# A change to a kernel

A Trainium2 kernel in Tile. Each change is traced through the code before it is run; then its result is given, and at the end why.

## The inputs

From the reference program:

~~~python
D_MODEL = 1024
BATCH = 1
SEQ = 1024
DEPTH = 1
GRID_W = 64
CTX_LEN = 256
EPS = 1e-6
CONV_W = 4
N_BRANCH = 3
S5_WIDTH = D_MODEL // 2
S5_GROUP = 16
S5_GROUPS = S5_WIDTH // S5_GROUP
S5_STATE = 64
M2_HEAD_DIM = 64
M2_INNER = D_MODEL
M2_HEADS = M2_INNER // M2_HEAD_DIM
M2_GROUPS = 4
M2_HPG = M2_HEADS // M2_GROUPS
M2_STATE = 64
M2_CHUNK = 128
M2_CONV_DIM = M2_INNER + 2 * M2_GROUPS * M2_STATE
LRU_WIDTH = D_MODEL // 2
LRU_BLOCKS = 8
LRU_BLOCK = LRU_WIDTH // LRU_BLOCKS
LRU_C = 8.0
N_EXPERTS = 16
CAPACITY = 2
D_EXPERT = D_MODEL
D_IN = S5_WIDTH + M2_INNER + M2_CONV_DIM + 2 * M2_HEADS + 2 * LRU_WIDTH + N_BRANCH * D_MODEL
kernel_name = 'hybrid_s5_ssd_rglru_ecmoe_diffusion'
~~~

The reference program's inputs, by name, type and shape:

~~~text
x: float32 [1, 1024, 1024]
c: float32 [1, 1024]
ctx: float32 [1, 256, 1024]
c_ctx: float32 [1024]
w_mod: float32 [1, 1024, 6144]
b_mod: float32 [1, 6144]
norm1_g: float32 [1, 1024]
norm2_g: float32 [1, 1024]
w_in: float32 [1, 1024, 7200]
s5_lam_re: float32 [1, 2, 32, 64]
s5_lam_im: float32 [1, 2, 32, 64]
s5_log_step: float32 [1, 2, 32]
s5_b_re: float32 [1, 2, 32, 64, 16]
s5_b_im: float32 [1, 2, 32, 64, 16]
s5_c_re: float32 [1, 2, 32, 16, 64]
s5_c_im: float32 [1, 2, 32, 16, 64]
s5_d: float32 [1, 512]
s5_w_glu: float32 [1, 512, 2048]
m2_conv_w: float32 [1, 4, 1536]
m2_conv_b: float32 [1, 1536]
m2_dt_bias: float32 [1, 2, 16]
m2_a_log: float32 [1, 2, 16]
m2_d: float32 [1, 16]
m2_norm_g: float32 [1, 1024]
m2_w_out: float32 [1, 1024, 1024]
lru_conv_w: float32 [1, 4, 512]
lru_conv_b: float32 [1, 512]
lru_w_a: float32 [1, 2, 8, 64, 64]
lru_b_a: float32 [1, 2, 512]
lru_w_x: float32 [1, 2, 8, 64, 64]
lru_b_x: float32 [1, 2, 512]
lru_lam: float32 [1, 2, 512]
lru_w_out: float32 [1, 512, 1024]
w_o: float32 [1, 1024, 1024]
moe_w_router: float32 [1, 1024, 16]
moe_w1: float32 [1, 16, 1024, 1024]
moe_w3: float32 [1, 16, 1024, 1024]
moe_w2: float32 [1, 16, 1024, 1024]
final_norm_g: float32 [1024]
~~~

## The kernel

This version passes the check below. Parts that the changes do not touch are left out, as marked.

~~~python
import math
from contextlib import ExitStack
import concourse.bass as bass
import concourse.tile as tile
from concourse import mybir
from concourse._compat import with_exitstack
F32 = mybir.dt.float32
F32R = mybir.dt.float32r
U32 = mybir.dt.uint32
I32 = mybir.dt.int32
AF = mybir.ActivationFunctionType
ALU = mybir.AluOpType
AX = mybir.AxisListType
PSUM = bass.MemoryType.PSUM
DRAM = bass.MemoryType.DRAM
P = 128
D = 1024
KC = 8
S = 1024
SC = 256
ST = S + SC
EPS = 1e-6
WPRI = 1500
T5B = 7
ERAW = 26
# ... lines 26 to 33 left out
OFF_U, OFF_Z, OFF_XBC, OFF_DT, OFF_XL, OFF_GL, OFF_G = 0, 512, 1536, 3072, 3104, 3616, 4128
def dap(t, off, dims):
    return bass.AP(tensor=t.tensor, offset=t.offset + off, ap=[list(d) for d in dims])
@with_exitstack
def backbone(ctx: ExitStack, tc: tile.TileContext, I, out, dbg=None, stop=None):
    nc = tc.nc
    V, A, G, T, Y = nc.vector, nc.scalar, nc.gpsimd, nc.tensor, nc.sync
    def emit(name, t, dt=F32):
        if dbg is None:
            return
        shape = tuple(t.shape)
        o = nc.dram_tensor("dbg_" + name, shape, dt, kind="ExternalOutput").ap()
        Y.dma_start(o, t)
        dbg.append("dbg_" + name)
    cp = ctx.enter_context(tc.tile_pool(name="const", bufs=1))
    dr = ctx.enter_context(tc.tile_pool(name="dram", bufs=1, space=DRAM))
    wstack = ctx.enter_context(ExitStack())
    wp = wstack.enter_context(tc.tile_pool(name="wp", bufs=2))
    psstack = ctx.enter_context(ExitStack())
    psp = psstack.enter_context(tc.tile_pool(name="psp", bufs=1, space=PSUM, reuse_waits="tile"))
    bankh = [lambda nm: psp.tile([P, 512], F32, tag="b", name=nm, bufs=5)]
    def bank(name):
        return bankh[0](name)
    def pbank(name):
        return psp.tile([P, 512], F32, tag="pp", name=name, bufs=3)
    ident = cp.tile([P, P], F32, name="ident")
    jp = cp.tile([P, P], F32, name="jp")
    G.iota(jp, pattern=[[1, P]], base=0, channel_multiplier=-1, allow_small_or_imprecise_dtypes=True)
    V.tensor_scalar(ident, jp, 0.0, None, op0=ALU.is_equal)
    mle = cp.tile([P, P], F32, name="mle")
    V.tensor_scalar(mle, jp, 0.0, None, op0=ALU.is_ge)
    mge = cp.tile([P, P], F32, name="mge")
    V.tensor_scalar(mge, jp, 0.0, None, op0=ALU.is_le)
    ones = cp.tile([P, P], F32, name="ones")
# ... lines 68 to 70 left out
    hstack = ExitStack()
    hp = hstack.enter_context(tc.tile_pool(name="hp", bufs=1))
    hxh = hp.tile([P, KC, S], F32R, name="hxh")
    hxl = hp.tile([P, KC, S], F32R, name="hxl")
    cstack = ExitStack()
    hcp = cstack.enter_context(tc.tile_pool(name="hcp", bufs=1, reuse_waits="tile"))
    hch = hcp.tile([P, KC, SC], F32R, name="hch")
    hcl = hcp.tile([P, KC, SC], F32R, name="hcl")
    pcols = cp.tile([P, P], F32, name="pcols")
    ccols = cp.tile([P, 64], F32, name="ccols")
    with tc.tile_pool(name="pq", bufs=1, reuse_waits="tile") as pq:
        prow = pq.tile([P, P], F32, name="prow")
        PC = {}
        at = 0
        G.memset(prow, 0.0)
        for nm, src, n in (("b_mod", I["b_mod"], 48), ("n1g", I["norm1_g"], 8), ("m2g", I["m2_norm_g"], 8),
                           ("m2cb", I["m2_conv_b"], 12), ("lcb", I["lru_conv_b"], 4),                            ("lba", I["lru_b_a"], 8), ("lbx", I["lru_b_x"], 8), ("llam", I["lru_lam"], 8)):
# ... lines 88 to 98 left out
    def pc(nm, k):
        return pcols[:, PC[nm] + k:PC[nm] + k + 1]
    with tc.tile_pool(name="p0", bufs=1, reuse_waits="tile") as p0:
# ... lines 102 to 104 left out
        scc = cp.tile([P, KC, 2], F32, name="scc")
# ... lines 106 to 109 left out
        for i in range(10):
            xt = p0.tile([P, D], F32, tag="xt", name=f"xt{i}", bufs=5)
            src = I["x"] if i < 8 else I["ctx"]
# ... lines 113 to 137 left out
        for j in range(KC):
            wm = p0.tile([P, 2048], F32, tag="wm", name=f"wm{j}", bufs=2)
# ... lines 140 to 142 left out
        mrow = p0.tile([2, 2048], F32, tag="wm", name="mrow", bufs=2)
# ... lines 144 to 166 left out
    def load_w(src, ld, col, m, nk, nm):
        with tc.high_priority(offset=WPRI):
            raw = wp.tile([P, nk, m], F32, tag="raw", name="raw_" + nm, bufs=3)
            Y.dma_start(raw, dap(src, col, [[ld, P], [P * ld, nk], [1, m]]))
            hi = wp.tile([P, nk, m], F32R, tag="whi", name="whi_" + nm, bufs=2)
            lo = wp.tile([P, nk, m], F32R, tag="wlo", name="wlo_" + nm, bufs=2)
            A.copy(hi, raw)
            V.tensor_sub(lo, raw, hi.bitcast(F32))
        return hi, lo
    def mm3(ps, wh, wl, xh, xl, nk, first=True, last=True):
        for k in range(nk):
            T.matmul(ps, wh(k), xh(k), start=(first and k == 0), stop=False)
            T.matmul(ps, wh(k), xl(k), start=False, stop=False)
            T.matmul(ps, wl(k), xh(k), start=False, stop=(last and k == nk - 1))
    def proj(col, m, joint, nm, evac):
        hi, lo = load_w(I["w_in"], 7200, col, m, KC, nm)
        chunks = [(0, 512, hxh, hxl, 0), (512, 512, hxh, hxl, 512)]
        if joint:
            chunks.append((1024, 256, hch, hcl, 0))
        for (t0, n, xh, xl, s0) in chunks:
            ps = pbank(f"pj_{nm}_{t0}")
            mm3(ps[:m, :n], lambda k: hi[:, k, :], lambda k: lo[:, k, :], lambda k: xh[:, k, s0:s0 + n], lambda k: xl[:, k, s0:s0 + n], KC)
            with tc.high_priority(offset=WPRI):
                evac(ps, t0, n)
    s5_dram = dr.tile([4, P, S], F32, name="s5_dram")
# ... lines 192 to 201 left out
    with tc.tile_pool(name="p1", bufs=1, reuse_waits="tile") as p1:
# ... lines 203 to 205 left out
        for e, nm in enumerate(("s5_lam_re", "s5_lam_im")):
# ... lines 207 to 217 left out
        V.tensor_scalar(a8, arai, 8.0, None, op0=ALU.mult)
# ... lines 219 to 255 left out
        if True:
# ... lines 257 to 270 left out
            lr, li = lam[:, 0], lam[:, 1]
# ... lines 272 to 311 left out
        def u_proj(ctile):
            u = p1.tile([P, 8, 160], F32, tag="ac", name=f"ush{ctile}", bufs=3)
            def ev(ps, t0, n):
# ... lines 315 to 324 left out
        def s5_tab(hb):
            ctile, half = divmod(hb, 2)
# ... lines 327 to 383 left out
            for jj in range(2):
                for e in range(2):
                    g = 2 * jj + e
                    lh = lambda h, q: cB[h, 2 * q, g0 + 2 * jj:g0 + 2 * jj + 2, :].rearrange("p g i -> p (g i)")
                    r = slice(32 * jj, 32 * jj + 32)
                    for q in range(2):
                        T.matmul(kf[r, e * 128:e * 128 + 128], lh(slice(0, 64), q), Gt[0:64, q, g, 0:128], start=(q == 0), stop=(q == 1))
                        T.matmul(kb[r, e * 144:e * 144 + 144], lh(slice(64, 128), q), Gt[64:128, q, g, :], start=(q == 0), stop=(q == 1))
            rsb = p1.tile([64, 240], F32, tag="rsb", name=f"rsb{hb}", bufs=2)
            for e in range(2):
                for o, src in ((slice(0, 112), kb[0:64, e * 144 + 32:e * 144 + 144]), (slice(112, 240), kf[0:64, e * 128:e * 128 + 128]),
                               (slice(112, 128), kb[0:64, e * 144:e * 144 + 16])):
                    if e == 0 and o.stop != 128:
                        V.tensor_scalar(rsb[:, o], src, par[:, 0:1], None, op0=ALU.mult)
                    else:
                        V.scalar_tensor_tensor(rsb[:, o], src, par[:, e:e + 1], rsb[:, o], op0=ALU.mult, op1=ALU.add)
            V.scalar_tensor_tensor(rsb[:, 112:128], eye16, d16[:, hb:hb + 1], rsb[:, 112:128], op0=ALU.mult, op1=ALU.add)
            Y.dma_start(rd[hb], rsb)
            M = p1.tile([P, 4, P], F32, tag="M", name=f"M{hb}", bufs=S5B["M"])
            for g in range(4):
                Y.dma_start(M[:, g, :], dap(rd[hb], g * 3840, [[16, 8], [240, 16], [1, P]]))
            st5[hb] = (co, si, rho, Pm, Gt, M)
        def s5_dat(hb):
            ctile, half = divmod(hb, 2)
            t5 = lambda nm, n=512: p1.tile([P, n], F32, tag="td", name=f"{nm}{hb}", bufs=5)
            co, si, rho, Pm, Gt, M = st5.pop(hb)
            U = p1.tile([P, 641], F32, tag="U", name=f"U{hb}", bufs=2)
            G.memset(U[:, 640:641], 0.0)
            Y.dma_start(U[:, 0:640], ud[hb])
            cx = bank(f"cx{hb}").rearrange("p (e g c) -> p e g c", e=4, g=4)
# ... lines 414 to 428 left out
            for e in range(2):
                vp = bank(f"vp{hb}_{e}").rearrange("p (g c) -> p g c", g=4)
# ... lines 431 to 433 left out
                vps.append(vp)
# ... lines 435 to 445 left out
            for e in range(2):
# ... lines 447 to 449 left out
                V.tensor_tensor_scan(w[0:64, :], rf[0:64, :], w[0:64, :], 0.0, op0=ALU.mult, op1=ALU.add)
                V.tensor_tensor_scan(w[64:128, ::-1], rf[64:128, ::-1], w[64:128, ::-1], 0.0, op0=ALU.mult, op1=ALU.add)
# ... lines 452 to 457 left out
            V.scalar_tensor_tensor(E2[1][:, 0:512], E2[1][:, 0:512], -1.0, tw[:, 0:512], op0=ALU.mult, op1=ALU.subtract)
            yp = bank(f"yp{hb}").rearrange("p (g c) -> p g c", g=4)
# ... lines 460 to 463 left out
            ys = p1.tile([P, 4, P], F32, tag="td", name=f"ys{hb}", bufs=5)
            A.copy(ys, yp)
            Y.dma_start(yd[hb], ys)
            if half == 1:
                yl = p1.tile([P, 8, P], F32, tag="ac", name=f"yl{ctile}", bufs=3)
                for g in range(8):
                    Y.dma_start(yl[16 * g:16 * g + 16], dap(yd[2 * ctile + g // 4], (g % 4) * P, [[512, 16], [16 * 512, 8], [1, P]]))
                yn = p1.tile([P, S], F32, tag="ac", name=f"yn{ctile}", bufs=3)
                A.activation(yn.rearrange("p (h t w) -> p t w h", h=2, t=8), yl.rearrange("p t (w h) -> p t w h", h=2), AF.Gelu_apprx_tanh)
                Y.dma_start(s5_dram[ctile], yn)
        def conv_proj(col, wcol, bias, nm, func, dst, tok=None):
            xp = p1.tile([P, 1286], F32, tag="xp", name="xp_" + nm, bufs=2)
            G.memset(xp[:, 0:2], 0.0)
            G.memset(xp[:, 1026:1029], 0.0)
            G.memset(xp[:, 1285:1286], 0.0)
            def ev(ps, t0, n):
                o = 2 + t0 if t0 < S else 1029
                A.copy(xp[:, o:o + n], ps[:, :n])
            proj(col, P, True, nm, ev)
            ac = p1.tile([P, 1283], F32, tag="ac", name="ac_" + nm, bufs=3)
            A.activation(ac, xp[:, 0:1283], AF.Identity, bias=bias, scale=wcol(0))
            for k in range(1, 4):
                V.scalar_tensor_tensor(ac, xp[:, k:k + 1283], wcol(k), ac, op0=ALU.mult, op1=ALU.add)
            if func is not None:
                A.activation(ac, ac, func)
            if tok is None:
# ... lines 490 to 494 left out
            for (c0, n) in ((8, 2), (0, 4), (4, 4)):
                tb = bank(f"xtb_{nm}{c0}")
                for q in range(n):
                    o = (c0 + q) * P if c0 < 8 else 1027 + q * P
                    T.transpose(tb[:, q * P:(q + 1) * P], ac[:, o:o + P], ident)
                ts_ = p1.tile([P, 512], F32, tag="td", name=f"ts_{nm}{c0}", bufs=5)
                A.copy(ts_[:, 0:n * P], tb[:, 0:n * P])
                if tok < 8:
                    o = dap(xed, c0 * P * 2048 + (tok // 2) * 512 + (tok % 2) * P, [[2048, P], [P * 2048, n], [1, P]])
                else:
                    o = dap(btd, c0 * P * 256 + (tok - 8) * P, [[256, P], [P * 256, n], [1, P]])
                Y.dma_start(o, ts_[:, 0:n * P].rearrange("p (c e) -> p c e", c=n))
        def xl_task(t):
            conv_proj(OFF_XL + t * P, lambda k: ccols[:, 48 + 4 * k + t:49 + 4 * k + t], pc("lcb", t), f"xl{t}", None, lambda ac: Y.dma_start(xcd[t], ac))
        def gl_task(t):
            def ev(ps, t0, n):
                gt = p1.tile([P, 512], F32, tag="td", name=f"gt{t}_{t0}", bufs=5)
                A.activation(gt, ps, AF.Gelu_apprx_tanh)
                Y.dma_start(gld[t][:, t0:t0 + n], gt)
            proj(OFF_GL + t * P, P, False, f"gl{t}", ev)
# ... lines 515 to 521 left out
        def xb_task(t):
            conv_proj(OFF_XBC + t * P, lambda k: ccols[:, 12 * k + t:12 * k + t + 1], pc("m2cb", t), f"xb{t}", AF.Silu, lambda ac: xb_store(t, ac), t)
        def dt_task():
            dtT = p1.tile([32, ST], F32, tag="ac", name="dtT", bufs=3)
            def dt_ev(ps, t0, n):
                A.activation(dtT[:, t0:t0 + n], ps[:32, :n], AF.Identity, bias=dtb)
            proj(OFF_DT, 32, True, "dt", dt_ev)
            pd = bank("pd")
# ... lines 530 to 538 left out
        for hb in range(8):
# ... lines 540 to 543 left out
            for _ in range(n):
                if tasks:
                    tasks.pop(0)()
        for t in tasks:
            t()
    if dbg is not None:
        emit("s5", s5_dram)
    cstack.close()
    def softplus(x, n, pool, nm):
        t = [pool.tile([P, n], F32, tag=f"sp{q}", name=f"sp{q}_{nm}", bufs=1) for q in range(3)]
        A.activation(t[0], x, AF.Abs)
        A.activation(t[0], t[0], AF.Exp, scale=-1.0)
        V.tensor_scalar(t[1], t[0], 2.0, None, op0=ALU.add)
        V.reciprocal(t[1], t[1])
        V.tensor_mul(t[0], t[0], t[1])
        V.tensor_mul(t[1], t[0], t[0])
        V.tensor_scalar(t[2], t[1], 1.0 / 15.0, None, op0=ALU.mult)
        for q in (13, 11, 9, 7, 5, 3):
            V.scalar_tensor_tensor(t[2], t[2], 1.0 / q, t[1], op0=ALU.add, op1=ALU.mult)
        V.scalar_tensor_tensor(t[2], t[2], 1.0, t[0], op0=ALU.add, op1=ALU.mult)
        V.tensor_scalar(t[1], x, 0.0, None, op0=ALU.max)
        V.scalar_tensor_tensor(x, t[2], 2.0, t[1], op0=ALU.mult, op1=ALU.add)
    lru_dram = dr.tile([4, P, S], F32, name="lru_dram")
    modd = dr.tile([4, D], F32, name="modd")
# ... lines 568 to 574 stand in the diff
        dtv = dt.rearrange("p (c d h) -> p c d h", c=10, d=2)
        arow = p2.tile([P, 32], F32, name="arow")
        Y.dma_start(arow, dap(I["m2_a_log"], 0, [[0, P], [1, 32]]))
        A.activation(arow, arow, AF.Exp)
        la = p2.tile(n3, F32, name="la")
        V.scalar_tensor_tensor(la.rearrange("p c d h -> p c (d h)"), dt.rearrange("p (c e) -> p c e", c=10), -1.0,
                               arow[:, None, :].to_broadcast([P, 10, 32]), op0=ALU.mult, op1=ALU.mult)
        lf = la.rearrange("p c d h -> p (c d h)")
        pA = bank("pA")
        T.matmul(pA[:, 0:320], mle, lf, start=True, stop=True)
        pT = bank("pT")
        T.matmul(pT[:, 0:320], ones, lf, start=True, stop=True)
        pB = bank("pB")
        T.matmul(pB[:, 0:320], mge, lf, start=True, stop=True)
        XA = p2.tile(n3, F32, name="XA")
        for d, pp_ in ((0, pA), (1, pB)):
            V.tensor_copy(XA[:, :, d], pp_[:, 0:320].rearrange("p (c d h) -> p c d h", c=10, d=2)[:, :, d])
        XL = p2.tile(n3, F32, name="XL")
        xlf = XL.rearrange("p c d h -> p (c d h)")
        V.tensor_scalar(xlf, dt, FMIN, None, op0=ALU.max)
        A.activation(xlf, xlf, AF.Ln)
        V.tensor_sub(XL, XA, XL)
        lim = p2.tile([P, 2, P], F32, name="lim")
        for d, m in enumerate((mle, mge)):
            V.tensor_scalar(lim[:, d], m, LHI - LLO, LLO, op0=ALU.mult, op1=ALU.add)
        At = p2.tile(n3, F32, name="At")
        V.tensor_copy(At.rearrange("p c d h -> p (c d h)"), pT[:, 0:320])
        dtd = p2.tile(n3, F32, name="dtd")
        V.tensor_sub(dtd, At, XA)
        V.tensor_scalar(dtd, dtd, 0.0, None, op0=ALU.min)
        A.activation(dtd, dtd, AF.Exp)
        V.tensor_mul(dtd, dtd, dtv)
        decS = p2.tile([P, 10, 16], F32, name="decS")
# ... lines 608 to 611 left out
        rw = p2.tile([32, S], F32, tag="Sn", name="rw", bufs=2)
        for h in range(2):
            pr_ = bank(f"prw{h}")
            for q in range(4):
                T.transpose(pr_[0:32, q * P:(q + 1) * P], XA[:, 4 * h + q].rearrange("p d h -> p (d h)"), ident)
            V.tensor_copy(rw[:, h * 512:(h + 1) * 512], pr_[0:32, :])
        for d in range(2):
            Y.dma_start(dap(rowsd, d * 4 * S, [[8 * S, 4], [S, 4], [1, S]]), rw[16 * d:16 * d + 16])
        Dc = p2.tile([P, 8], F32, name="Dc")
        for hh in range(2):
            Y.dma_start(Dc[64 * hh:64 * hh + 64, :], dap(I["m2_d"], hh, [[0, 64], [2, 8]]))
        ssum = p2.tile([P, S], F32, name="ssum")
        cf = lambda k: (8, 9)[k] if k < 2 else k - 2
        cb = lambda k: (9, 8)[k] if k < 2 else 9 - k
        def states():
            Sp = None
            v16 = lambda t: t.rearrange("p (h e) -> p h e", h=16)
# ... lines 629 to 635 stand in the diff
                    G.tensor_mul(v16(xd), v16(xk[:, 0:D]), dtd[:, c, d, :, None].to_broadcast([P, 16, 64]))
                    for g in range(4):
                        T.matmul(st[g // 2][64 * d:64 * d + 64, (g % 2) * 256:(g % 2 + 1) * 256],
                                 xk[:, D + 64 * g:D + 64 * g + 64], xd[:, 256 * g:256 * g + 256], start=True, stop=True)
                Sn = p2.tile([P, D], F32, tag="Sn", name=f"Sn{k}", bufs=2)
                if k > 0:
                    V.tensor_mul(v16(Sn), v16(Sp), decS[:, k, :, None].to_broadcast([P, 16, 64]))
                for q in range(2):
                    sl = slice(q * 512, (q + 1) * 512)
                    if k == 0:
                        V.tensor_copy(Sn[:, sl], st[q])
                    else:
                        V.tensor_add(Sn[:, sl], Sn[:, sl], st[q])
                if k > 0:
                    Y.dma_start(xed[cf(k + 1)][0:64, :, 256:512], Sn[0:64].rearrange("p (g e) -> p g e", g=4))
                    Y.dma_start(xed[cb(k + 1)][64:128, :, 256:512], Sn[64:128].rearrange("p (g e) -> p g e", g=4))
                Sp = Sn
# ... lines 653 to 667 stand in the diff
            xe = p2.tile([P, 512], F32, tag="xe", name=f"xe{g}{c}", bufs=3)
            Y.dma_start(xe, xed[c][:, g, :])
            bc_ = p2.tile([P, 2, P], F32, tag="bc", name=f"bc{g}{c}", bufs=3)
            Y.dma_start(bc_, bcd[g][:, :, q0:q0 + P])
            Bc, Cd = bc_[0:64, 0, :], bc_[:, 1, :]
            rowb = p2.tile([P, 2, 4, P], F32, tag="rowb", name=f"rowb{g}{c}", bufs=3)
            Y.dma_start(rowb.rearrange("p d h q -> p (d h) q"), dap(rowsd, g * 8 * S + q0, [[0, P], [S, 8], [1, P]]))
            dec = p2.tile([P, 4, P], F32, tag="dec", name=f"dec{g}{c}", bufs=2)
            for d in range(2):
                A.activation(dec[64 * d:64 * d + 64], rowb[64 * d:64 * d + 64, d], AF.Exp)
            pcb = bank(f"pcb{g}{c}")
            T.matmul(pcb[:, 0:P], Bc, Cd[0:64, :], start=True, stop=True)
            for d in range(2):
                for h in range(4):
                    V.scalar_tensor_tensor(rowb[:, d, h], rowb[:, d, h], XL[:, c, d, 4 * g + h:4 * g + h + 1], lim[:, d], op0=ALU.subtract, op1=ALU.min)
            A.activation(rowb, rowb, AF.Exp)
            G.tensor_add(rowb[:, 0], rowb[:, 0], rowb[:, 1])
            V.tensor_mul(rowb[:, 0], rowb[:, 0], pcb[:, None, 0:P].to_broadcast([P, 4, P]))
            G.tensor_mul(dec, dec, Cd[:, None, :].to_broadcast([P, 4, P]))
            if c % 4 == 0:
                for t in range(2):
                    yps[t] = bank(f"yps{g}{c}{t}")
            for t in range(2):
                for hh in range(2):
                    h = 2 * t + hh
                    o_ = yps[t][64 * hh:64 * hh + 64, (c % 4) * P:(c % 4 + 1) * P]
                    xh_ = xe[:, h * 64:(h + 1) * 64]
                    T.matmul(o_, xh_, rowb[:, 0, h], start=True, stop=False)
                    T.matmul(o_, xe[:, 256 + h * 64:256 + (h + 1) * 64], dec[:, h], start=False, stop=True)
            if c % 4 == 3:
                cs = slice((c // 4) * 512, (c // 4 + 1) * 512)
                xq = p2.tile([P, 2, 512], F32, tag="xq", name=f"xq{g}{c}", bufs=1)
                Y.dma_start(xq, xbcd[g][:, :, cs])
                zq = p2.tile([P, 2, 512], F32, tag="zq", name=f"zq{g}{c}", bufs=1)
                Y.dma_start(zq, szd[g][:, :, cs])
                for t in range(2):
                    tt = 2 * g + t
# ... lines 705 to 810 stand in the diff
                    Y.dma_start(lw[64 * hh:64 * hh + 64, e, :, 64 * hh:64 * hh + 64],
                                dap(I[nm], (2 * t + hh) * 4096, [[64, 64], [8 * 4096, 2], [1, 64]]))
            hs = None
            for d in range(2):
                r, ig = lt("lr"), lt("li")
                G.memset(r[:, 1024:1027], 0.0)
                G.memset(ig[:, 1024:1027], 0.0)
                for e, (dst, bn) in enumerate(((r, "lba"), (ig, "lbx"))):
                    for (t0, n) in ((0, 512), (512, 512), (1027, 256)):
                        ps = bank(f"lps{t}{d}{e}{t0}")
                        T.matmul(ps[:, :n], lw[:, e, d, :], xc[:, t0:t0 + n], start=True, stop=True)
                        A.activation(dst[:, t0:t0 + n], ps[:, :n], AF.Sigmoid, bias=pc(bn, 4 * d + t))
                a, q = lt("la"), lt("lq")
                A.activation(a, r, AF.Exp, scale=lsc[:, 0, 4 * d + t:4 * d + t + 1])
                A.activation(r, r, AF.Tanh, scale=lsc[:, 1, 4 * d + t:4 * d + t + 1])
                V.tensor_mul(q, a, a)
                V.scalar_tensor_tensor(q, q, 1.0, r, op0=ALU.add, op1=ALU.mult)
                A.activation(q, q, AF.Sqrt)
                V.tensor_mul(ig, ig, xc)
# ... lines 830 to 836 stand in the diff
                    V.tensor_tensor_scan(q[:, 0:S][:, ::-1], a[:, 0:S][:, ::-1], ig[:, 0:S][:, ::-1], q[:, 1027:1028], op0=ALU.mult, op1=ALU.add)
                    V.tensor_add(hs, hs, q[:, 0:S])
                    gl = a[:, 0:S]
# ... lines 840 to 859 stand in the diff
                for n in range(4):
                    mr = p3b.tile([P, 512], F32, tag="mr", name=f"mr{q}{n}", bufs=1)
                    r = slice(32 * n, 32 * n + 1)
# ... lines 863 to 882 stand in the diff
    rp = ctx.enter_context(tc.tile_pool(name="rp", bufs=1, reuse_waits="tile"))
    affT = rp.tile([16, S], F32, name="affT")
    def rstd_of(ssq, v):
        V.tensor_scalar(v[:, 0:1], ssq, 1.0 / D, EPS, op0=ALU.mult, op1=ALU.add)
        A.activation(v[:, 1:2], v[:, 0:1], AF.Sqrt)
        V.reciprocal(v[:, 2:3], v[:, 1:2])
        V.tensor_mul(v[:, 3:4], v[:, 2:3], v[:, 2:3])
        V.tensor_mul(v[:, 3:4], v[:, 3:4], v[:, 0:1])
        V.tensor_scalar(v[:, 3:4], v[:, 3:4], -0.5, 1.5, op0=ALU.mult, op1=ALU.add)
        V.tensor_mul(v[:, 2:3], v[:, 2:3], v[:, 3:4])
        return v[:, 2:3]
    with tc.tile_pool(name="p4", bufs=1, reuse_waits="tile") as p4:
        def split4(src, nm):
            raw = p4.tile([P, D], F32, tag="raw4", name="r_" + nm, bufs=3)
            Y.dma_start(raw, src)
            a = p4.tile([P, D], F32R, tag="hl4", name="h_" + nm, bufs=16)
            b = p4.tile([P, D], F32R, tag="hl4", name="l_" + nm, bufs=16)
            A.copy(a, raw)
            V.tensor_sub(b, raw, a.bitcast(F32))
            return a, b
        wo = []
        for k in range(KC):
            wo.append(split4(dap(I["w_o"], k * P * D, [[D, P], [1, D]]), f"wo{k}"))
        bc = {}
        for nm, r in (("m2", 0), ("m3", 1), ("m4", 2)):
            t = p4.tile([P, D], F32, name="bc_" + nm)
            Y.dma_start(t, dap(modd, r * D, [[0, P], [1, D]]))
            bc[nm] = t
        g2 = p4.tile([P, D], F32, tag="raw4", name="g2", bufs=3)
        Y.dma_start(g2, dap(I["norm2_g"], 0, [[0, P], [1, D]]))
        V.scalar_tensor_tensor(bc["m4"], bc["m4"], 1.0, g2, op0=ALU.add, op1=ALU.mult)
        wr = p4.tile([P, KC, 16], F32, name="wr")
        Y.dma_start(wr, dap(I["moe_w_router"], 0, [[16, P], [16 * P, KC], [1, 16]]))
        for i in range(8):
            xr = p4.tile([P, D], F32, tag="xr", name=f"xr{i}", bufs=2)
            xi = p4.tile([P, D], F32, tag="raw4", name=f"xi{i}", bufs=3)
            Y.dma_start(xi, dap(I["x"], i * P * D, [[D, P], [1, D]]))
            for n in range(2):
                ps = pbank(f"wo{i}{n}")
                sl = slice(n * 512, (n + 1) * 512)
                mm3(ps, lambda k: ms[k][0][:, i * P:(i + 1) * P], lambda k: ms[k][1][:, i * P:(i + 1) * P],
                    lambda k: wo[k][0][:, sl], lambda k: wo[k][1][:, sl], KC)
                with tc.high_priority(offset=200):
                    V.tensor_mul(xr[:, sl], ps, bc["m2"][:, sl])
# ... lines 927 to 930 left out
            A.activation(h2, xr, AF.Square, accum_out=v[:, 4:5])
# ... lines 932 to 936 left out
            for n in range(2):
                tb = bank(f"h2t{i}{n}")
# ... lines 939 to 941 left out
                A.copy(h2T[:, n * 512:(n + 1) * 512], tb)
            lg = bank(f"lg{i}")
            for k in range(KC):
                T.matmul(lg[:, 0:16], h2T[:, k * P:(k + 1) * P], wr[:, k, :], start=(k == 0), stop=(k == KC - 1))
# ... lines 946 to 949 left out
            V.reciprocal(sm[:, 18:19], sm[:, 17:18])
            V.tensor_scalar(sm[:, 0:16], sm[:, 0:16], sm[:, 18:19], None, op0=ALU.mult)
            lt = bank(f"lt{i}")
            T.transpose(lt[0:16, 0:P], sm[:, 0:16], ident)
            V.tensor_copy(affT[:, i * P:(i + 1) * P], lt[0:16, 0:P])
    if dbg is not None:
        emit("acc", accd); emit("h2", h2d); emit("affT", affT)
# ... lines 957 to 961 left out
    for r in range(16):
        sl = slice(8 * r, 8 * r + 8)
        V.max(wts[:, sl], affT)
        V.max_index(idu[:, sl], wts[:, sl], affT)
        if r < 15:
            V.match_replace(affT, wts[:, sl], affT, -1.0)
    V.tensor_copy(idf, idu)
    pi_ = bank("pidx_")
# ... lines 970 to 973 left out
    if dbg is not None:
        emit("idx", idu, U32)
    mp.release()
    with tc.tile_pool(name="p5", bufs=1, reuse_waits="tile") as p5:
        m5 = p5.tile([P, D], F32, name="m5")
        Y.dma_start(m5, dap(modd, 3 * D, [[0, P], [1, D]]))
        fg = p5.tile([P, D], F32, name="fg")
        Y.dma_start(fg, dap(I["final_norm_g"], 0, [[0, P], [1, D]]))
        def wload(src, e, j, nm):
            raw = p5.tile([P, D], F32, tag="eraw", name=f"er_{nm}{e}_{j}", bufs=ERAW)
            Y.dma_start(raw, dap(src, e * D * D + j * D, [[KC * D, P], [1, D]]))
            a = p5.tile([P, D], F32R, tag="ehi", name=f"eh_{nm}{e}_{j}", bufs=4)
            b = p5.tile([P, D], F32R, tag="elo", name=f"el_{nm}{e}_{j}", bufs=4)
            A.copy(a, raw)
            (G if j % 4 == 3 else V).tensor_sub(b, raw, a.bitcast(F32))
            return a, b
        def tsplit(src, nm):
            a = p5.tile([P, KC, P], F32R, tag="thi", name="th_" + nm, bufs=2)
            b = p5.tile([P, KC, P], F32R, tag="tlo", name="tl_" + nm, bufs=2)
            sv = src.rearrange("s (p j) -> s j p", j=KC)
            for n in range(2):
                tb = bank(f"tb_{nm}{n}")
# ... lines 996 to 998 left out
                A.copy(a[:, 4 * n:4 * n + 4], tv)
                V.tensor_sub(b[:, 4 * n:4 * n + 4], tv, a[:, 4 * n:4 * n + 4].bitcast(F32))
            return a, b
        def mm_e(pss, X, src, e, nm):
            for j in range(KC):
                a, b = wload(src, e, j, nm)
                for n in range(2):
                    sl = slice(n * 512, (n + 1) * 512)
                    T.matmul(pss[n], X[0][:, j, :], a[:, sl], start=(j == 0), stop=False)
                    T.matmul(pss[n], X[1][:, j, :], a[:, sl], start=False, stop=False)
                    T.matmul(pss[n], X[0][:, j, :], b[:, sl], start=False, stop=(j == KC - 1))
        def stage_a(e):
            xs = p5.tile([P, D], F32, tag="xs", name=f"xs{e}", bufs=2)
            G.indirect_dma_start(out=xs, out_offset=None, in_=h2d[:, :],
# ... lines 1013 to 1015 left out
            mm_e(h1, X, I["moe_w1"], e, "w1")
            h3 = [psp5.tile([P, 512], F32, tag="h3", name=f"h3_{e}{n}", bufs=2) for n in range(2)]
            mm_e(h3, X, I["moe_w3"], e, "w3")
            hid = p5.tile([P, D], F32, tag="hid", name=f"hid{e}", bufs=2)
            for n in range(2):
                sl = slice(n * 512, (n + 1) * 512)
                A.activation(hid[:, sl], h1[n], AF.Silu)
                V.tensor_mul(hid[:, sl], hid[:, sl], h3[n])
            return hid
        def stage_b(e, hid):
            X = tsplit(hid, f"h{e}")
            py = [psp5.tile([P, 512], F32, tag="py", name=f"py_{e}{n}", bufs=2) for n in range(2)]
            mm_e(py, X, I["moe_w2"], e, "w2")
            ys = p5.tile([P, D], F32, tag="ysm", name=f"ysm{e}", bufs=2)
            for n in range(2):
                sl = slice(n * 512, (n + 1) * 512)
                V.scalar_tensor_tensor(ys[:, sl], py[n], wtT[:, e:e + 1], m5[:, sl], op0=ALU.mult, op1=ALU.mult)
            G.indirect_dma_start(out=accd[:, :], out_offset=bass.IndirectOffsetOnAxis(ap=idx[:, e:e + 1], axis=0),
                                 in_=ys, in_offset=None, compute_op=ALU.add)
        psstack.close()
        psp5 = tc.alloc_tile_pool(name="psp5", bufs=1, space=PSUM, reuse_waits="tile")
        bankh[0] = lambda nm: psp5.tile([P, 512], F32, tag="tb", name=nm, bufs=2)
        prev = None
        for e in range(16):
            hid = stage_a(e)
            if prev is not None:
                stage_b(*prev)
            prev = (e, hid)
        stage_b(*prev)
        psp5.release()
        for i in range(8):
# ... lines 1047 to 1050 left out
            A.activation(o, t, AF.Square, accum_out=v[:, 4:5])
            rs = rstd_of(v[:, 4:5], v)
            V.scalar_tensor_tensor(o, t, rs, fg, op0=ALU.mult, op1=ALU.mult)
            Y.dma_start(dap(out, i * P * D, [[D, P], [1, D]]), o)
_INS = ['x', 'c', 'ctx', 'c_ctx', 'w_mod', 'b_mod', 'norm1_g', 'norm2_g', 'w_in', 's5_lam_re', 's5_lam_im', 's5_log_step', 's5_b_re', 's5_b_im', 's5_c_re', 's5_c_im', 's5_d', 's5_w_glu', 'm2_conv_w', 'm2_conv_b', 'm2_dt_bias', 'm2_a_log', 'm2_d', 'm2_norm_g', 'm2_w_out', 'lru_conv_w', 'lru_conv_b', 'lru_w_a', 'lru_b_a', 'lru_w_x', 'lru_b_x', 'lru_lam', 'lru_w_out', 'w_o', 'moe_w_router', 'moe_w1', 'moe_w3', 'moe_w2', 'final_norm_g']
def build(inputs, dbg=None, stop=None):
# ... lines 1057 to 1059 left out
    arrays, I = {}, {}
    for name in _INS:
        a = np.ascontiguousarray(inputs[name])
        arrays[f"in_{name}_dram"] = a
        I[name] = nc.dram_tensor(f"in_{name}_dram", a.shape, mybir.dt.from_np(a.dtype), kind="ExternalInput").ap()
    out = nc.dram_tensor("out_0_dram", (1, S, D), F32, kind="ExternalOutput").ap()
    with tile.TileContext(nc, schedule_with_timeline_sim=True) as tc:
        backbone(tc, I, out, dbg=dbg, stop=stop)
# ... lines 1068 to 1073 left out
~~~

## The check

Each version is built for the chip and then run in the instruction-level simulator with its race detector on. The run must end, and the outputs must be finite and agree with the reference within bounds. A version can fail by a data race, a semaphore race, a deadlock, NaN or inf, wrong values, a read of memory that it has not written, or a refusal by the build. The simulator fills memory that was never written with NaN and refuses most reads of bytes that still belong to an earlier tile. Tile gives a tile its slot at its first write; tiles of one tag take their slots in the order in which the code first writes them, while other ready work may be reordered; a deadlock over slots is found when the kernel is built.

## Change 1, to the kernel above

~~~diff
--- before.py
+++ after.py
@@ -568,7 +568,7 @@
     m2_dram = [dr.tile([P, 2, S], F32, name=f"m2_dram{g}") for g in range(4)]
     rowsd = dr.tile([4, 2, 4, S], F32, name="rowsd")
     rbd = dr.tile([1, S], F32, name="rbd")
-    gmd = [dr.tile([P, S], F32, name=f"gmd{d}") for d in range(KC)]
+    gtd = [[dr.tile([P, S], F32, name=f"gtd{b}{d}") for d in range(KC)] for b in range(3)]
     with tc.tile_pool(name="p2", bufs=1, reuse_waits="tile") as p2:
         n3 = [P, 10, 2, 16]
         softplus(dt, 320, p2, "d")
@@ -629,7 +629,7 @@
             for k in range(9):
                 st = [bank(f"st{k}_{q}") for q in range(2)]
                 for d, c in ((0, cf(k)), (1, cb(k))):
-                    xk = p2.tile([P, 1280], F32, tag="xk", name=f"xk{k}{d}", bufs=3)
+                    xk = p2.tile([P, 1283], F32, tag="xk", name=f"xk{k}{d}", bufs=3)
                     Y.dma_start(xk[:, 0:D].rearrange("p (g e) -> p g e", g=4), xed[c][:, :, 0:256])
                     Y.dma_start(xk[:, D:D + 256], btd[c])
                     xd = p2.tile([P, D], F32, tag="xd", name=f"xd{k}{d}", bufs=2)
@@ -653,15 +653,16 @@
         def z_task(t):
             def ev(ps, t0, n):
                 zt = p2.tile([P, 512], F32, tag="zt", name=f"zt{t}{t0}", bufs=3)
-                A.activation(zt, ps, AF.Silu)
+                A.activation(zt, ps, AF.Tanh, scale=0.5)
+                V.scalar_tensor_tensor(zt, zt, 1.0, ps, op0=ALU.add, op1=ALU.mult)
                 Y.dma_start(szd[t // 2][:, t % 2, t0:t0 + n], zt)
             proj(OFF_Z + t * P, P, False, f"z{t}", ev)
-        def gate_task(d):
+        def gate_task(b, d):
             def ev(ps, t0, n):
-                zt = p2.tile([P, 512], F32, tag="zt", name=f"gz{d}{t0}", bufs=3)
-                A.activation(zt, ps, AF.Sigmoid)
-                Y.dma_start(gmd[d][:, t0:t0 + n], zt)
-            proj(OFF_G + D + d * P, P, False, f"gm{d}", ev)
+                zt = p2.tile([P, 512], F32, tag="zt", name=f"gz{b}{d}{t0}", bufs=3)
+                A.activation(zt, ps, AF.Tanh, scale=0.5)
+                Y.dma_start(gtd[b][d][:, t0:t0 + n], zt)
+            proj(OFF_G + b * D + d * P, P, False, f"gt{b}{d}", ev)
         yps = {}
         def chunk(g, c):
             q0 = c * P
@@ -705,106 +706,26 @@
                     V.scalar_tensor_tensor(xq[:, t], xq[:, t], Dc[:, tt:tt + 1], yps[t], op0=ALU.mult, op1=ALU.add)
                     V.tensor_mul(xq[:, t], xq[:, t], zq[:, t])
                     if tt == 0:
-                        A.activation(ssum[:, cs], xq[:, t], AF.Square)
+                        A.activation(ssum[:, cs], xq[:, t], AF.Square, scale=0.5)
                     else:
-                        A.activation(zq[:, t], xq[:, t], AF.Square)
+                        A.activation(zq[:, t], xq[:, t], AF.Square, scale=0.5)
                         G.tensor_add(ssum[:, cs], ssum[:, cs], zq[:, t])
                 Y.dma_start(m2_dram[g][:, :, cs], xq)
         states()
         z_task(0)
         z_task(1)
-        fill = []
-        for g in range(3):
-            fill += [lambda t=2 * g + 2: z_task(t), lambda d=2 * g: gate_task(d), lambda t=2 * g + 3: z_task(t), lambda d=2 * g + 1: gate_task(d)]
-        fill += [lambda: gate_task(6), lambda: gate_task(7)]
-        for g in range(4):
-            for c in range(8):
-                chunk(g, c)
-                if c % 2 == 0 and fill:
-                    fill.pop(0)()
-        rbc = p2.tile([P, S], F32, tag="xd", name="rbc", bufs=2)
-        for h in range(2):
-            pr_ = bank(f"rb{h}")
-            T.matmul(pr_, ones, ssum[:, h * 512:(h + 1) * 512], start=True, stop=True)
-            sl = rbc[:, h * 512:(h + 1) * 512]
-            V.tensor_scalar(sl, pr_, 1.0 / D, EPS, op0=ALU.mult, op1=ALU.add)
-        A.activation(rbc, rbc, AF.Sqrt)
-        V.reciprocal(rbc, rbc)
-        Y.dma_start(rbd, rbc[0:1, :])
-    if dbg is not None:
-        [emit(f"m2{g}", m2_dram[g]) for g in range(4)]; emit("rbc", rbd)
-    if stop == "p2":
-        hstack.close()
-        return
-    mgd = [dr.tile([KC, P, S], F32, name=f"mgd{i}") for i in range(2)]
-    mstack = ExitStack()
-    def load_y(pool, src, n, scale=None):
-        hi, lo = [], []
-        for k in range(n):
-            raw = pool.tile([P, S], F32, tag="mg", name="yraw", bufs=2)
-            Y.dma_start(raw, src[k])
-            if scale is not None:
-                V.tensor_scalar(raw, raw, scale(k), None, op0=ALU.mult)
-            a = pool.tile([P, S], F32R, name=f"yhi{k}")
-            b = pool.tile([P, S], F32R, name=f"ylo{k}")
-            A.copy(a, raw)
-            V.tensor_sub(b, raw, a.bitcast(F32))
-            hi.append(a)
-            lo.append(b)
-        return hi, lo
-    def sigm(pool, ps, nm):
-        t = pool.tile([P, 512], F32, tag="sg", name=nm, bufs=3)
-        A.activation(t, ps, AF.Sigmoid)
-        return t
-    def branch(pool, src, n, w, wcols, gate, nm, prev, done, scale=None, rbc=None, hook=None, gsrc=None):
-        hi, lo = load_y(pool, src, n, scale)
-        for d in range(KC):
-            if hook is not None:
-                hook(d)
-            ws = [load_w(w, wcols, c0 + d * P, P, n, f"{nm}{d}_{c0}") for c0 in range(0, wcols, D)]
-            if gsrc is None:
-                gw = load_w(I["w_in"], 7200, OFF_G + gate * D + d * P, P, KC, f"{nm}g{d}")
-            else:
-                gt = pool.tile([P, S], F32, tag="gt", name=f"gt{nm}{d}", bufs=2)
-                Y.dma_start(gt, gsrc[d])
-            mg = pool.tile([P, S], F32, tag="mg", name=f"mg{nm}{d}", bufs=2)
-            if prev is not None:
-                Y.dma_start(mg, prev[d])
-            for h in range(2):
-                sl = slice(h * 512, (h + 1) * 512)
-                po = []
-                for q, (wh, wl) in enumerate(ws):
-                    ps = bank(f"bo{nm}{d}{h}{q}")
-                    mm3(ps, lambda k: wh[:, k, :], lambda k: wl[:, k, :], lambda k: hi[k][:, sl], lambda k: lo[k][:, sl], n)
-                    po.append(ps)
-                if gsrc is None:
-                    pg = pbank(f"bg{nm}{d}{h}")
-                    mm3(pg, lambda k: gw[0][:, k, :], lambda k: gw[1][:, k, :], lambda k: hxh[:, k, sl], lambda k: hxl[:, k, sl], KC)
-                with tc.high_priority(offset=WPRI):
-                    sg = sigm(pool, pg, "sgg") if gsrc is None else gt[:, sl]
-                    if len(po) == 2:
-                        s2 = sigm(pool, po[1], "sgl")
-                        V.tensor_mul(s2, s2, po[0])
-                        V.tensor_mul(mg[:, sl], s2, sg)
-                    else:
-                        if rbc is not None:
-                            G.tensor_mul(sg, sg, rbc[:, sl])
-                        V.tensor_mul(sg, sg, po[0])
-                        V.tensor_add(mg[:, sl], mg[:, sl], sg)
-            done(d, mg)
-    with tc.tile_pool(name="p3a", bufs=1, reuse_waits="tile") as p3a:
-        lsp = p3a.tile([P, 8], F32, name="lsp")
+        lsp = p2.tile([P, 8], F32, name="lsp")
         V.tensor_scalar(lsp, pcols[:, PC["llam"]:PC["llam"] + 8], -1.0, None, op0=ALU.mult)
-        softplus(lsp, 8, p3a, "l")
-        lsc = p3a.tile([P, 2, 8], F32, name="lsc")
+        softplus(lsp, 8, p2, "l")
+        lsc = p2.tile([P, 2, 8], F32, name="lsc")
         V.tensor_scalar(lsc[:, 0], lsp, -8.0, None, op0=ALU.mult)
         V.tensor_scalar(lsc[:, 1], lsp, 8.0, None, op0=ALU.mult)
         SQE = math.sqrt(EPS)
         def lru_tile(t):
-            lt = lambda nm, b=1: p3a.tile([P, 1283], F32, tag=nm, name=f"{nm}{t}", bufs=b)
+            lt = lambda nm: p2.tile([P, 1283], F32, tag="xk" if nm in ("lr", "li", "la") else nm, name=f"{nm}{t}", bufs=3 if nm in ("lr", "li", "la") else 1)
             xc = lt("lxc")
             Y.dma_start(xc, xcd[t])
-            lw = p3a.tile([P, 2, 2, P], F32, tag="lw", name=f"lw{t}", bufs=1)
+            lw = p2.tile([P, 2, 2, P], F32, tag="lw", name=f"lw{t}", bufs=1)
             G.memset(lw, 0.0)
             for e, nm in enumerate(("lru_w_a", "lru_w_x")):
                 for hh in range(2):
@@ -830,7 +751,7 @@
                 V.scalar_tensor_tensor(ig, q, SQE, ig, op0=ALU.max, op1=ALU.mult)
                 if d == 0:
                     V.tensor_tensor_scan(q[:, 1027:1283], a[:, 1027:1283], ig[:, 1027:1283], 0.0, op0=ALU.mult, op1=ALU.add)
-                    hs = p3a.tile([P, S], F32, tag="lh", name=f"lh{t}", bufs=1)
+                    hs = p2.tile([P, S], F32, tag="xd", name=f"lh{t}", bufs=2)
                     V.tensor_tensor_scan(hs, a[:, 0:S], ig[:, 0:S], q[:, 1282:1283], op0=ALU.mult, op1=ALU.add)
                 else:
                     V.tensor_tensor_scan(q[:, 1027:1283][:, ::-1], a[:, 1027:1283][:, ::-1], ig[:, 1027:1283][:, ::-1], 0.0, op0=ALU.mult, op1=ALU.add)
@@ -840,20 +761,60 @@
                     Y.dma_start(gl, gld[t])
                     V.tensor_mul(hs, hs, gl)
                     Y.dma_start(lru_dram[t], hs)
-        branch(p3a, s5_dram, 4, I["s5_w_glu"], 2 * D, 0, "s", None, lambda d, mg: Y.dma_start(mgd[0][d], mg),
-               hook=lambda d: lru_tile(d // 2) if d % 2 == 0 else None)
+        gates = [lambda b=b, d=d: gate_task(b, d) for b in range(3) for d in range(KC)]
+        zs = [lambda t=t: z_task(t) for t in range(2, 8)]
+        lrus = [lambda t=t: lru_tile(t) for t in range(4)]
+        for g in range(4):
+            for c in range(8):
+                chunk(g, c)
+                if c in (1, 4) and zs:
+                    zs.pop(0)()
+                elif gates:
+                    gates.pop(0)()
+                if c == 6:
+                    lrus.pop(0)()
+        while gates:
+            gates.pop(0)()
+        rbc = p2.tile([P, S], F32, tag="xd", name="rbc", bufs=2)
+        for h in range(2):
+            pr_ = bank(f"rb{h}")
+            T.matmul(pr_, ones, ssum[:, h * 512:(h + 1) * 512], start=True, stop=True)
+            sl = rbc[:, h * 512:(h + 1) * 512]
+            V.tensor_scalar(sl, pr_, 1.0 / D, EPS, op0=ALU.mult, op1=ALU.add)
+        A.activation(rbc, rbc, AF.Sqrt)
+        V.reciprocal(rbc, rbc)
+        Y.dma_start(rbd, rbc[0:1, :])
     if dbg is not None:
-        emit("lru", lru_dram)
+        [emit(f"m2{g}", m2_dram[g]) for g in range(4)]; emit("rbc", rbd)
+    if stop == "p2":
+        hstack.close()
+        return
+    mgd = [dr.tile([P, S], F32, name=f"mgd{d}") for d in range(KC)]
+    hstack.close()
     with tc.tile_pool(name="p3b", bufs=1, reuse_waits="tile") as p3b:
         rbc = p3b.tile([P, S], F32, name="rbc3")
-        Y.dma_start(rbc, dap(rbd, 0, [[0, P], [1, S]]))
+        m2h = p3b.tile([P, 8], F32, name="m2h")
+        V.tensor_scalar(m2h, pcols[:, PC["m2g"]:PC["m2g"] + 8], 0.5, None, op0=ALU.mult)
+        def load_y(pool, src, nm, scale=None):
+            raw = p3b.tile([P, S], F32, tag="yr", name="yr_" + nm, bufs=2)
+            Y.dma_start(raw, src)
+            if scale is not None:
+                V.scalar_tensor_tensor(raw, raw, scale, rbc, op0=ALU.mult, op1=ALU.mult)
+            a = pool.tile([P, S], F32R, name="yhi_" + nm)
+            b = pool.tile([P, S], F32R, name="ylo_" + nm)
+            A.copy(a, raw)
+            V.tensor_sub(b, raw, a.bitcast(F32))
+            return a, b
+        def mmy(ps, w, y, sl):
+            mm3(ps, lambda k: w[0][:, k, :], lambda k: w[1][:, k, :], lambda k: y[k][0][:, sl], lambda k: y[k][1][:, sl], len(y))
         pmr = [pbank(f"pmr{q}") for q in range(2)]
         def mod_part(j):
-            for q in range(2):
-                wm = p3b.tile([P, 2048], F32, tag="wm2", name=f"wm{j}{q}", bufs=2)
-                Y.dma_start(wm, dap(I["w_mod"], j * 6 * D + 2 * D + q * 2 * D, [[KC * 6 * D, P], [1, 2048]]))
-                for n in range(4):
-                    T.matmul(pmr[q][32 * n:32 * n + 1, :], scc[:, j, 0:1], wm[:, n * 512:(n + 1) * 512], start=(j == 0), stop=(j == KC - 1))
+            for q in range(4):
+                wm = p3b.tile([P, 1024], F32, tag="wm2", name=f"wm{j}{q}", bufs=2)
+                Y.dma_start(wm, dap(I["w_mod"], j * 6 * D + 2 * D + q * D, [[KC * 6 * D, P], [1, 1024]]))
+                for n in range(2):
+                    r = 32 * (2 * (q % 2) + n)
+                    T.matmul(pmr[q // 2][r:r + 1, :], scc[:, j, 0:1], wm[:, n * 512:(n + 1) * 512], start=(j == 0), stop=(j == KC - 1))
             if j < KC - 1:
                 return
             for q in range(2):
@@ -863,20 +824,61 @@
                     Y.dma_start(mr[r], dap(I["b_mod"], 2 * D + q * 2 * D + n * 512, [[1, 1], [1, 512]]))
                     V.tensor_add(mr[r], mr[r], pmr[q][r, :])
                     Y.dma_start(dap(modd, q * 2 * D + n * 512, [[1, 1], [1, 512]]), mr[r])
-        branch(p3b, [m2_dram[k // 2][:, k % 2, :] for k in range(8)], 8, I["m2_w_out"], D, 1, "m", mgd[0], lambda d, mg: Y.dma_start(mgd[1][d], mg), scale=lambda k: pc("m2g", k), rbc=rbc, hook=mod_part, gsrc=gmd)
-    mp = tc.alloc_tile_pool(name="mp", bufs=1, reuse_waits="tile", side="right")
-    ms = []
-    def mdone(d, mg):
-        a = mp.tile([P, S], F32R, name=f"mhi{d}")
-        b = mp.tile([P, S], F32R, name=f"mlo{d}")
-        A.copy(a, mg)
-        V.tensor_sub(b, mg, a.bitcast(F32))
-        ms.append((a, b))
-        if dbg is not None:
-            emit(f"merged{d}", mg)
-    with tc.tile_pool(name="p3c", bufs=1, reuse_waits="tile") as p3c:
-        branch(p3c, lru_dram, 4, I["lru_w_out"], D, 2, "l", mgd[1], mdone)
-    hstack.close()
+        def half(nm):
+            return p3b.tile([P, 512], F32, tag="sg", name=nm, bufs=3)
+        with tc.tile_pool(name="p3a", bufs=1, reuse_waits="tile") as p3a:
+            ys = [load_y(p3a, s5_dram[k], f"s{k}") for k in range(4)]
+            yl = [load_y(p3a, lru_dram[k], f"l{k}") for k in range(4)]
+            Y.dma_start(rbc, dap(rbd, 0, [[0, P], [1, S]]))
+            ym = []
+            for d in range(KC):
+                wv, wg = [load_w(I["s5_w_glu"], 2 * D, c0 + d * P, P, 4, f"s{d}_{c0}") for c0 in (0, D)]
+                wl = load_w(I["lru_w_out"], D, d * P, P, 4, f"l{d}")
+                mg = p3b.tile([P, S], F32, tag="mg", name=f"mgs{d}", bufs=2)
+                for h in range(2):
+                    sl = slice(h * 512, (h + 1) * 512)
+                    gt = p3b.tile([P, 2, 512], F32, tag="gt", name=f"gt{d}{h}", bufs=2)
+                    for e, b in enumerate((0, 2)):
+                        Y.dma_start(gt[:, e], gtd[b][d][:, sl])
+                    pv, pg, pl_ = bank(f"bov{d}{h}"), bank(f"bog{d}{h}"), bank(f"bol{d}{h}")
+                    mmy(pg, wg, ys, sl)
+                    mmy(pv, wv, ys, sl)
+                    mmy(pl_, wl, yl, sl)
+                    with tc.high_priority(offset=WPRI):
+                        s2, s3 = half("s2"), half("s3")
+                        A.activation(s2, pg, AF.Tanh, scale=0.5)
+                        V.scalar_tensor_tensor(s2, s2, 1.0, pv, op0=ALU.add, op1=ALU.mult)
+                        V.scalar_tensor_tensor(s2, gt[:, 0], 1.0, s2, op0=ALU.add, op1=ALU.mult)
+                        V.scalar_tensor_tensor(s3, gt[:, 1], 1.0, pl_, op0=ALU.add, op1=ALU.mult)
+                        V.scalar_tensor_tensor(mg[:, sl], s2, 0.5, s3, op0=ALU.mult, op1=ALU.add)
+                Y.dma_start(mgd[d], mg)
+                ym.append(load_y(p3b, m2_dram[d // 2][:, d % 2, :], f"m{d}", m2h[:, d:d + 1]))
+                mod_part(d)
+        mp = tc.alloc_tile_pool(name="mp", bufs=1, reuse_waits="tile", side="right")
+        ms = []
+        for d in range(KC):
+            wm_ = load_w(I["m2_w_out"], D, d * P, P, KC, f"m{d}")
+            mg = p3b.tile([P, S], F32, tag="mg", name=f"mgm{d}", bufs=2)
+            Y.dma_start(mg, mgd[d])
+            gt = p3b.tile([P, S], F32, tag="gt", name=f"gtm{d}", bufs=2)
+            Y.dma_start(gt, gtd[1][d])
+            for h in range(2):
+                sl = slice(h * 512, (h + 1) * 512)
+                ps = bank(f"bom{d}{h}")
+                mmy(ps, wm_, ym, sl)
+                with tc.high_priority(offset=WPRI):
+                    s3 = half("s3")
+                    V.scalar_tensor_tensor(s3, gt[:, sl], 1.0, ps, op0=ALU.add, op1=ALU.mult)
+                    V.tensor_add(mg[:, sl], mg[:, sl], s3)
+            a = mp.tile([P, S], F32R, name=f"mhi{d}")
+            b = mp.tile([P, S], F32R, name=f"mlo{d}")
+            A.activation(a, mg, AF.Copy, scale=0.5)
+            V.scalar_tensor_tensor(b, mg, 0.5, a.bitcast(F32), op0=ALU.mult, op1=ALU.subtract)
+            ms.append((a, b))
+            if dbg is not None:
+                emit(f"merged{d}", mg)
+    if dbg is not None:
+        emit("lru", lru_dram)
     wstack.close()
     accd = dr.tile([S, D], F32, name="accd")
     h2d = dr.tile([S, D], F32, name="h2d")
~~~

### Trace

1. Hunks in order.
- DRAM: `gmd` becomes `gtd[3][8]`.
- `xk` grows from 1280 to 1283 columns, still `bufs=3`.
- `z_task` uses Tanh plus a VectorE op reading PSUM `ps`; `gate_task(b, d)` stores a raw tanh for three gates.
- `Square` gains `scale=0.5`. The old fill loop, `rbc`, `load_y`, `sigm` and `branch` are removed. `lsp`, `lsc` and the LRU tiles move to p2, with `lr`, `li`, `la` on tag `xk`.
- `hs` moves to tag `xd`, `bufs=2`.
- A new fill loop follows, then `rbc`, `mgd` as 8 tiles, an earlier `hstack.close()`, `m2h`, a new `load_y`, `mmy`, and `mod_part` with four 1024-wide loads.
- A merged s5/LRU loop in p3a (tags `sg`, `gt`, `mg`, `yr`, bank `b`), then the m2 loop with halved `mhi`/`mlo`.

2. Do the new factors give the reference values? tanh(x/2)+1 = 2·sigmoid(x), so `zt` = 2·silu(z) and `xq` is doubled. `Square` with `scale=0.5` squares the true value, so `ssum` and `rbc` are unchanged. `m2h` = 0.5·g cancels the doubling in `m2_dram`. `rbc` is per token along the free axis, so applying it before the matmul equals applying it after. First loop: `s2` = 4·glu·gate0, halved to 2×; `s3` = 2×; `mg` = 2×. The second loop adds 2×m2, and `a`, `b` take 0.5·`mg`. Gate indices (0, 2) and 1 match the old s5 = 0, lru = 2, m2 = 1. The scaling is consistent.

3. Is any `szd` read before it is written? `chunk(g, c)` reads `szd[g][:, :, cs]` at c = 3 and c = 7. `szd[0]` comes from `z_task(0)`, `z_task(1)` before the loop. At g = 0, c = 1 and 4 run z2, z3 (`szd[1]`); g = 1 runs z4, z5; g = 2 runs z6, z7 for `szd[3]`, first read at g = 3, c = 3. Each write precedes its read in code.

4. Are all 24 gates issued? g = 0, 1, 2 pop 6 each (18). At g = 3 `zs` is empty and c = 0 to 5 pop the last 6. `lrus.pop(0)` at c = 6 runs four times for four entries. All `proj` calls stand before `hstack.close()`, and no later line names `hxh` or `hxl`.

5. Does tag `xk` with 3 slots deadlock in `lru_tile`? For d = 0 the first writes are `r` (memset), `ig` (memset), `a` (Exp): three slots. For d = 1, `r` takes the slot freed after `q = (q+1)·r` of d = 0, `ig` the one freed after the `hs` scan, `a` the one freed after that scan too. None of those readers needs a d = 1 tile. `q` on `lq` with `bufs=1` waits for `q[:, 1282:1283]` to be read by the same scan. `gl = a[:, 0:S]` reuses a slot already held. The `states()` tiles free after their own matmuls. No cycle. In `states()` columns 1280 to 1282 of `xk` stay unwritten, but reads stop at `D + 64*3 + 64` = 1280.

6. Tag `xd`: `hs` holds one slot from the d = 0 scan to `Y.dma_start(lru_dram[t], hs)`, with no other `xd` tile between. `rbc` follows after `lh3`. Two slots suffice.

7. Bank tag `b` has 5 slots, and `lru_tile` now runs at c = 6 while `yps[0]`, `yps[1]` (first written at c = 4, read at c = 7) are open. That leaves three for `lps…` and `pcb`, each freed by one Sigmoid or one `tensor_mul`. Slots come from a free pool at first write, so `lps` cycles through three. `pcb` of c = 7 comes after the last `lps`, which depends on nothing in chunk 7. Closed.

8. `load_w` with `whi`/`wlo` at `bufs=2`: the merged loop loads three weights, `wv`, `wg`, `wl`, per d. `wv` takes slot one, `wg` slot two. `wl` waits until one of them has been read for both h = 0 and h = 1. Code order puts `mmy(pl_, wl, yl, sl)` of h = 0 before the h = 1 matmuls, so those must move ahead. Can they? Bank first-write order is fixed as written: pg0, pv0, pl0, pg1, pv1, pl1. pg1 is first written only after pl0 is. pl0's first matmul reads `wl`'s hi tile. That tile needs a `whi` slot, freed only when `wg` (last read by pg1) or `wv` (last read by pv1) is released. The cycle is pl0 → `whi_l0` slot → release of `wg`/`wv` → pg1/pv1 → pl0. Free banks do not help, since the order within tag `b` binds. In the old `branch`, s5 also held three weights (`ws` two, `gw` one) against `bufs=2`, which has to be reconciled: there `gw` fed `pbank` tag `pp`, so h = 1's `bank` matmuls could run before `pg` of h = 0, with four of five banks in use, releasing `ws`. The new code puts all three outputs on tag `b`, which removes that escape. The printed `load_w` keeps `bufs=2` and no hunk changes it. This is a slot deadlock at d = 0.

9. SBUF, p3 peak per partition in KiB: p3b `rbc3` 4, `yr` 8, `ym` 8×2×4 = 64, `wm2` 8, `mr` 2, `sg` 6, `mg` 8, `gt` 8 = 108; p3a 16×4 = 64; `wp` 3×4 + 2×4 + 2×4 = 28. Sum 200, plus the const pool, only partly printed, against about 208 usable. The total cannot be formed in bytes. `mp` (64) opens after p3a closes, for the same peak. p2's total also rests on left-out lines; it gains `lxc`, `lq`, `lw`, about 12 KiB. A space refusal is possible, not shown.

10. Remaining places. `mod_part`: q = 0 writes `pmr[0]` rows 0, 32; q = 1 rows 64, 96; q = 2, 3 do the same in `pmr[1]`, matching the old column map. Each row is its own quadrant, and the Trainium skill, "PSUM — Partial Sum Buffer", states that groups in different quadrants of one bank are independent. Each new VectorE op has one PSUM input at most. `rbc3` is loaded before `load_y(… f"m{d}")` reads it. `mgd[d]` is written before the second loop reads it.

11. Weighing. Values, indices and the p2 tags close. The cycle in step 8 does not depend on timing: three live weights, two `whi` slots, and a fixed first-write order on tag `b`. The build should find it. A space refusal (step 9) could be raised in the same build but is not established by printed lines, so it ranks second. The forecast is a deadlock over slots.

Verdict before the run: it deadlocks (chance of passing: 7 in 100).

### Result

The version deadlocked.

~~~text
DeadlockException: Deadlock detected!
Tile whi_l0_8476 (needed by I-8478, InstTensorCopy from kernel.py::173) is waiting for a slot of tag 'whi' of pool 'wp' (bufs=2); all of that tag's slots are held by whi_s0_0_8464, whi_s0_1024_8470.
Tile raw_l1_8615 (needed by I-8616, InstDMACopy from kernel.py::170) is waiting for a slot of tag 'raw' of pool 'wp' (bufs=3); all of that tag's slots are held by raw_l0_8474, raw_s1_0_8603, raw_s1_1024_8609.
Tile gt10_8622 (needed by I-8623, InstDMACopy from kernel.py::842) is waiting for a slot of tag 'gt' of pool 'p3b' (bufs=2); all of that tag's slots are held by gt00_8481, gt01_8530.
If the tiles on a line above must be live at the same time, raise bufs= for their tag or give some of them another tag.
  line 1073, in kernel: nc, arrays = build(inputs)
  line 1068, in build: with tile.TileContext(nc, schedule_with_timeline_sim=True) as tc:
~~~

## Trying a fix

Step 8 found this fault: `whi_l0` waits while `whi_s0_0` and `whi_s0_1024` hold both `whi` slots; `raw_l1` and `gt10` wait downstream. Putting `pl_` on `pbank` lets both halves of `pg` and `pv` finish first. A third `whi`/`wlo` slot would cost 8 KiB of tight SBUF.

~~~diff
--- before.py
+++ after.py
@@ -841,5 +841,5 @@
                     for e, b in enumerate((0, 2)):
                         Y.dma_start(gt[:, e], gtd[b][d][:, sl])
-                    pv, pg, pl_ = bank(f"bov{d}{h}"), bank(f"bog{d}{h}"), bank(f"bol{d}{h}")
+                    pv, pg, pl_ = bank(f"bov{d}{h}"), bank(f"bog{d}{h}"), pbank(f"bol{d}{h}")
                     mmy(pg, wg, ys, sl)
                     mmy(pv, wv, ys, sl)
~~~

The four `pg` and `pv` tiles of one d fit in the five `b` slots, so `wv` and `wg` are released without any `pl_`. On `pp`, `pmr` comes to hold two of three slots and `pl_` cycles through the last, each tile freed by its `s3`. The `sg` order closes too. SBUF is unchanged; the left-out totals and a hidden later fault are the remaining risks, and they weigh less than the closed cycle. Chance of passing: 83 in 100.

The patched version passed the check.

The run confirms that tag `b`'s order closed the cycle: one tag changed and the check passes, though the patched version was not run on a chip. The patch cures the fault for the check and keeps the merged loop. It gives up overlap among `pl_` tiles: once `pmr` holds two `pp` slots, each waits for the release of the one before. No printed line calls for a second mend.

## Why change 1 failed

The check's rule decides it: tiles of one tag are first written in code order, so a waiting tile holds back every later tile of its tag, even with slots free. A weight slot, in turn, is released only after its last reader, here an h = 1 matmul.

Before the change the third weight, `gw`, fed `pg` through `pbank`, so the order within tag `b` did not bind it.

On a chip. The build stops while the instructions are being ordered, so no program exists and nothing reaches a chip.

The trace in hindsight. Step 8 decided it, down to the tag that had protected the old `branch`; the patched version bears it out, since it moves only `pl_` to `pbank`. No second fault lay behind it.

Step 9 rested on left-out lines (const pool, p2) and said so; its 108 + 64 + 28 = 200 KiB recounts. The patched version has the same SBUF tiles and builds, so the space refusal was no fault. It runs the change's p2 code as printed, so its pass bears out steps 3 to 7 in the simulator.

To carry over. When loops are merged so that one trip loads more tiles through a shared helper, count the tiles live at once against that tag's `bufs`. If they exceed it, check whether the holders' last readers write a tag whose code order puts them behind the waiting tile's first reader.
